# A change to a kernel

A Trainium2 kernel in raw Bass. Each change is traced through the code before it is run; then its result is given, and at the end why.

## The inputs

From the reference program:

~~~python
D_MODEL = 2048
BATCH = 1
SEQ = 256
DEPTH = 1
GRID_W = 64
CTX_LEN = 256
Q_BLOCK = 128
HEAD_DIM = 128
BRANCH_W = 512
N_BRANCHES = 4
MIX_W = N_BRANCHES * BRANCH_W
A_HEADS = 4
A_KV_HEADS = 2
B_HEADS = 4
NA_KH = 8
NA_KW = 16
C_HEADS = 4
C_KV_HEADS = 2
WINDOW = 128
D_HEADS = 4
MLA_KV_RANK = 512
MLA_NOPE = 128
MLA_ROPE = 64
MLA_V = 128
MLA_QK = MLA_NOPE + MLA_ROPE
ROPE_THETA = 10000.0
EPS = 1e-6
IN_SPLITS = (
    A_HEADS * HEAD_DIM, A_KV_HEADS * HEAD_DIM, A_KV_HEADS * HEAD_DIM, BRANCH_W,
    B_HEADS * HEAD_DIM, B_HEADS * HEAD_DIM, B_HEADS * HEAD_DIM, BRANCH_W,
    C_HEADS * HEAD_DIM, C_KV_HEADS * HEAD_DIM, C_KV_HEADS * HEAD_DIM, BRANCH_W,
    D_HEADS * MLA_QK, MLA_KV_RANK, MLA_ROPE, BRANCH_W,
)
IN_COLS = sum(IN_SPLITS)
PLE_DIM = 256
SSM_HEAD_DIM = 64
SSM_INNER = D_MODEL
SSM_HEADS = SSM_INNER // SSM_HEAD_DIM
SSM_GROUPS = 4
SSM_STATE = 128
SSM_CONV = 4
SSM_CHUNK = 128
SSM_HPG = SSM_HEADS // SSM_GROUPS
ATT_HEAD_DIM = 64
FFN_CONV = 3
def setup_inputs(seed=0):
    out = dict(first_inputs(seed))
    for name, value in second_inputs(seed + 1).items():
        if name != "x":
            out[name + "_2"] = value
    return out
def setup_inputs(seed=0):
    import zlib
    import numpy as np
    out = dict(_drawn_inputs(seed))
    spreads = {}
    factors = {'ctx': 3.539,
     'norm_g': 8.0,
     'b_ada': 8.0,
     'a_q_g': 8.0,
     'a_k_g': 8.0,
     'b_q_g': 8.0,
     'b_k_g': 8.0,
     'b_rpb': 8.0,
     'c_q_g': 8.0,
     'c_k_g': 8.0,
     'c_sink': 8.0,
     'd_q_g': 8.0,
     'd_k_g': 8.0,
     'd_kv_g': 8.0,
     'd_w_uk': 6.962,
     'attn_norm_g_2': 3.142,
     'conv_b_2': 28.072,
     'd_skip_2': 200.0,
     'ssm_norm_g_2': 37.776,
     'q_norm_g_2': 67.683,
     'k_norm_g_2': 8.0,
     'sinks_2': 200.0,
     'ffn_norm_g_2': 13.317,
     'ffn_conv_b_2': 13.267,
     'ple_norm_g_2': 200.0,
     'ple_post_g_2': 200.0}
    for name, (base, spread) in spreads.items():
        noise = np.random.default_rng([zlib.crc32(name.encode()), seed]).standard_normal(out[name].shape)
        drawn = base * np.exp(spread * noise) if base else spread * noise
        out[name] = __import__('jax').numpy.asarray(drawn.astype(out[name].dtype))
    for name, factor in factors.items():
        out[name] = (out[name] * factor).astype(out[name].dtype)
    return out
~~~

## The kernel

This version passes the check below. Parts that the changes do not touch are left out, as marked.

~~~python
from contextlib import ExitStack
import numpy as np
import concourse.bass as bass
from concourse import mybir
F32 = mybir.dt.float32
FR = mybir.dt.float32r
I32 = mybir.dt.int32
ALU = mybir.AluOpType
ACT = mybir.ActivationFunctionType
AX = mybir.AxisListType.X
P = 128
D = 2048
NT = 2
KD = D // P
# ... lines 15 to 19 left out
RING = 4
ADA_RING = 11
W = 512
A0, B0, C0, D0 = 0, 1536, 3584, 5120
CKV, DROPE, DG = 5888, 6400, 6464
JOBS1 = [(512, 512, 4, 0), (0, 512, 2, None), (1024, 512, 2, None),
# ... lines 26 to 29 left out
JOBS2 = ([(5152, 512, "T"), (5120, 32, "N")] + [(c, 512, "T") for c in range(5664, 8224, 512)]
# ... lines 31 to 77 left out
def build(nc, a, out):
    ctx = ExitStack()
    with ctx:
        BASE = 16512
        def at(name, off, shape, dt=F32):
            return nc.alloc_sbuf_tensor_at(name, list(shape), dt, offset=BASE + 4 * off)
        def sem(name):
            return ctx.enter_context(nc.semaphore(name))
# ... lines 86 to 93 stand in the diff
        SEL = at("sel", 52440, [P, 2])
        ST = at("st", 52576, [P, 632])
# ... lines 96 to 98 left out
        ADA = [at(f"ada_ring{i}", o, [P, 1024]) for i, o in enumerate(
            (24576, 25600, 26624, 37888, 38912, 39936, 40960, 41984, 49984, 48448, 47104))]
        GW = [at(f"gate_w{i}", o, [P, 1024]) for i, o in enumerate((40960, 47936))]
        GACC = [at(f"gate_acc{i}", o, [P, W]) for i, o in enumerate((41984, 48960, 22528, 25152))]
# ... lines 103 to 107 left out
        PX = at("px", 35840, [P, NT, IN1])
        PC = at("pc", 20480, [P, NT, PCW])
# ... lines 110 to 130 left out
        H = at("h", 43008, [P, NT, D])
        GATE = at("gate", 47104, [P, D])
# ... lines 133 to 139 stand in the diff
        CV = at("conv_tmp", 37888, [P, 2, 4, 256])
        CVE = at("conv_tanh", 39936, [P, 2, 4, 256])
# ... lines 142 to 149 left out
        MR = [at(f"m_ring{i}", o, [P, 4, P]) for i, o in enumerate((51032, 51544, 8192))]
        RR = [at(f"r_ring{i}", o, [P, 4, P]) for i, o in enumerate((47104, 47616, 43008, 43520))]
# ... lines 152 to 154 left out
        KC2 = at("const2", 50000, [P, 5 * P])
        FRQ = at("freq", 50640, [P, 8])
# ... lines 157 to 163 stand in the diff
        MKR = at("swa_mask_r", 42112, [P, 256], FR)
        KDUP = [at(f"k_dup{t}", o, [P, 8, P]) for t, o in enumerate((4096, 7168))]
        JUNK3 = at("junk3", 48128, [P, W])
        AG = at("acc_g", 47104, [P, 4, 256])
        AU = at("acc_u", 48128, [P, 4, 256])
        EG = at("tanh_g", 49152, [P, 4, 256])
        UX = at("up_x", 51032, [P, 4, 256])
        FC = at("ffn_cols", 50176, [P, 352])
        FROW = at("ffn_rows", 50528, [P, 3, P])
        PIN = at("p_in", 47104, [P, NT, 256])
        PXH, PXL = at("p_hi", 49152, [P, 512], FR), at("p_lo", 49664, [P, 512], FR)
# ... lines 175 to 177 left out
        bank = [ctx.enter_context(nc.psum_tensor(f"bank{i}", [P, 512], F32)) for i in range(8)]
# ... lines 179 to 196 left out
        w_in = [sem(f"w_loaded{i}") for i in range(RING)]
        hi_ready = sem("hi_ready")
        lo_ready = sem("lo_ready")
        tile_used = sem("tile_used")
# ... lines 201 to 246 left out
        g_ready, e_ready, ff_ready, ff_hi, ff_lo = (sem("ffn_g"), sem("ffn_exp"), sem("ffn_product"),
# ... lines 248 to 261 left out
        N_IN1, J_IN1 = 0, 8
        N_KV, J_KV = N_IN1 + 15 * 8, J_IN1 + 15
        N_O1, J_O1 = N_KV + 4, J_KV + 2
        N_IN2, J_IN2 = N_O1 + 32, J_O1 + 4
        N_O2, J_O2 = N_IN2 + 16 * 8 + 1, J_IN2 + 17
        N_PP, J_PP = N_O2 + 64, J_O2 + 4
        N_UP, J_UP = N_PP + 4, J_PP + 4
        N_DN, J_DN = N_UP + 22 * 8, J_UP + 22
        N_PG, J_PG = N_DN + 4 * 22, J_DN + 4
        N_END = N_PG + 32
        R_X, R_KV, R_O1, R_IN2, R_O2, R_PP, R_UP, R_PG = 0, 16, 20, 28, 36, 52, 53, 61
        TILES, LAST = [], {}
        def banks_of(j):
            return bank[0:4] if j % 2 == 0 else bank[4:8]
# ... lines 276 to 283 left out
        def kv_banks(j):
            return banks_of(j + 1)
# ... lines 286 to 298 left out
        PP_BANKS = ((0, 1), (2, 3), (0, 1), (7, 4))
        def round_bank(r):
            if r < R_O1:
                return bank[6 + r % 2]
            if R_O1 <= r < R_IN2 or R_O2 <= r < R_PP:
                return bank[(2, 4, 5)[r - R_O2] if 0 <= r - R_O2 < 3 else (2, 6, 7, 3)[r % 4]]
            return bank[((4, 5, 6, 7) if R_UP <= r < R_PG else (2, 3, 6, 7))[r % 4]]
# ... lines 306 to 325 left out
        IN1_T, KV_T, O1_T, IN2_T, O2_T, DN_T, PP_T, PG_T = (tiles_of(x) for x in
                                                            ("in1", "kv", "o1", "in2", "o2", "dn", "pp", "pg"))
        for n, (jj, g) in enumerate(IN1_ORDER):
# ... lines 329 to 331 left out
        for first, jobs in ((N_KV, KV_T), (N_O1, O1_T),
                            (N_IN2, IN2_T), (N_O2, O2_T), (N_PP, PP_T), (N_UP, [[(0, 0, 2, 0, W)] * 8] * 22),
                            (N_DN, DN_T), (N_PG, PG_T)):
# ... lines 335 to 421 left out
        def norm_rounds(gain, base=0):
# ... lines 423 to 425 left out
        def row_rounds(src, gain, base):
            return [([src[:, t, (2 * r + i) * P:(2 * r + i + 1) * P] for i in range(2) for t in range(NT)],
                     [(256 * i, 256 * i + 256, COLS[:, gain + 2 * r + i:gain + 2 * r + i + 1], None) for i in range(2)]
                     if gain is not None else [(0, 512, None, None)], base + 512 * r)
                    for r in range(src.shape[2] // 256)]
        ROUNDS = {
            R_X: [([H0N[:, t, k * P:(k + 1) * P] for t in range(NT)] + [CX[:, t, k * P:(k + 1) * P] for t in range(NT)],
                   [(256 * w, 256 * w + 256, SB[:, k, w:w + 1], BB[:, k, w:w + 1]) for w in range(2)], 512 * k)
                  for k in range(KD)],
            R_KV: [([PX[:, t, CKV + k * P:CKV + (k + 1) * P] for t in range(NT)]
# ... lines 436 to 447 stand in the diff
                if not first:
                    sp.wait_ge(lo_ready, n - (RING - 1))
                sp.dma_start(dst, src).then_inc(w_in[slot], 16)
            def load_tile(n, tile):
                w, r0, k, c, width = tile
                load(n, raw[:, n % RING, 0:k * width].rearrange("p (k n) -> p k n", k=k),
                     w[r0:r0 + k * P, c:c + width].rearrange("(k p) n -> p k n", p=P), n % RING, n < RING)
            def load_wide(n, k, slot, w, r0, col):
                load(n, raw[:, slot, :].rearrange("p (k n) -> p k n", k=2),
                     w[r0:r0 + 256, bass.ds(col, W)].rearrange("(k p) n -> p k n", p=P), slot)
            for n in range(N_ADA):
                slot = n % ADA_RING
# ... lines 460 to 463 left out
                sp.dma_start(ADA[slot][:, :].rearrange("p (k n) -> p k n", k=2),
                             ada_tile(n).rearrange("(k p) n -> p k n", p=P)).then_inc(ada_in[slot], 16)
# ... lines 466 to 474 left out
            for n in range(6, N_KV):
                jj, g = IN1_ORDER[n]
# ... lines 477 to 496 left out
            for j in range(4):
                sp.wait_ge(evac, J_PG + j + 1)
                sp.dma_start(out[0, :, j * W:(j + 1) * W].rearrange("(t p) n -> p t n", p=P),
                             H[:, :, j * W:(j + 1) * W]).then_inc(s_out, 16)
            sp.wait_ge(s_out, 64)
        @block.gpsimd
        def _(g):
# ... lines 504 to 568 left out
            g.wait_ge(tile_used, N_KV)
# ... lines 570 to 578 left out
            g.dma_start(H[:, :, :], a["x"][0].rearrange("(t p) n -> p t n", p=P)).then_inc(s_h, 16)
# ... lines 580 to 586 left out
            g.wait_ge(evac, J_IN2)
            g.dma_start(h_dram, H[:, :, :]).then_inc(s_hs, 16)
# ... lines 589 to 594 left out
            g.dma_start(H[:, :, :], h_dram).then_inc(s_h, 16)
# ... lines 596 to 605 left out
            g.wait_ge(tile_used, N_PG)
# ... lines 607 to 613 left out
        def _(act):
            own = Chain(act, a_own)
            def hi(n, slot, size, count):
                act.wait_ge(w_in[slot], count)
                if not (isinstance(n, int) and n < RING):
                    act.wait_ge(tile_used, n - (RING - 1))
                nc.scalar.activation(whi[:, slot, 0:size], raw[:, slot, 0:size], ACT.Copy).then_inc(hi_ready, 1)
# ... lines 621 to 623 left out
            def copy(dst, src):
                return nc.scalar.activation(dst, src, ACT.Copy)
            def phase(first, end, copy_out, later=None, moving=None, begin=None):
                for n in range(begin or first + 2, end + 2):
# ... lines 628 to 630 left out
                    if n - 2 in LAST:
                        act.wait_ge(tile_used, n - 1)
# ... lines 633 to 639 left out
            def one_round(first, k):
                r, (_, pieces, place) = first + k, ROUNDS[first][k]
                act.wait_ge(tr, r + 1)
                if pieces[0][3] is not None and r % 2 == 1:
                    if r >= 2:
                        act.wait_ge(xl_ready, r - 1)
                    for c0, c1, scale, shift in pieces:
                        ins = nc.scalar.activation(TMP[:, 1, c0:c1], round_bank(r)[:, c0:c1], ACT.Identity, scale=scale,
                                                   bias=shift)
                    own(ins)
# ... lines 650 to 656 stand in the diff
                        ins = nc.scalar.activation(dst, src, ACT.Copy, scale=scale)
                    else:
                        ins = nc.scalar.activation(dst, src, ACT.Identity, scale=scale, bias=shift)
                ins.then_inc(xh_ready, 1)
            def job_squares(first, junk):
                def f(j, back):
                    k = j - first
                    if back != (4 if k < 3 else 3):
                        return
                    act.wait_ge(evac, j + 1)
                    for t in range(NT):
                        ins = nc.scalar.activation(junk[:, 0:W], H[:, t, k * W:(k + 1) * W], ACT.Square,
                                                   accum_out=ST[:, 112 + 4 * t + k:113 + 4 * t + k])
                        if t == 0 or k < 3:
                            own(ins)
                    if k == 3:
                        ins.then_inc(sums, 1)
                return f
            def groups(first, todo, b0=6):
                for k, (src, dst) in enumerate(todo, first):
# ... lines 677 to 681 left out
                    copy(dst, b).then_inc(ht_copied, 1)
# ... lines 683 to 693 left out
            def copy_pt(u, buf):
# ... lines 695 to 697 left out
                copy(buf[:, u % 2, :], bank[2 + u % 2][:, :]).then_inc(pt_copied, 1)
# ... lines 699 to 719 left out
            for n in range(N_ADA):
                if n % 8 == 7:
# ... lines 722 to 725 left out
                    copy(MOD[:, j % 4, :], bank[4][:, :]).then_inc(evac, 1)
# ... lines 727 to 740 left out
            def out_in1(j):
                c, w, nt, pc = JOBS1[j - J_IN1]
# ... lines 743 to 748 left out
                for tt in range(nt):
                    dst = PX[:, tt, c:c + w] if tt < NT else PC[:, tt - NT, pc:pc + w]
# ... lines 751 to 795 left out
            act.wait_ge(tile_used, N_O1)
            out_kv(J_KV + 1)
            attend1(8, 32, True)
            def gate_rows(j):
                if j == J_O1:
                    for k in range(4):
                        act.wait_ge(s_gp, k + 1)
                        copy(GATE[:, k * W:(k + 1) * W], bank[(2, 3, 6, 7)[k]][:, :]).then_inc(s_gt, 1)
# ... lines 804 to 808 left out
            def out_in2(j):
# ... lines 810 to 813 left out
                if kind == "N":
                    copy(DTF[0:32, :], b[0][0:32, 0:256]).then_inc(dt_rows, 1)
# ... lines 816 to 821 left out
                for t in range(NT):
                    if c < 2048:
                        dst = Z[:, t, c:c + w]
                    elif c < 7200:
                        dst = Q2[:, t, c - 5152:c - 5152 + w]
                    else:
                        dst = KV2[:, t, c - 7200:c - 7200 + w]
                    ins = nc.scalar.activation(dst, b[t][:, 0:w], ACT.Copy, scale=ST[:, 40 + t:41 + t])
                ins.then_inc(evac, 1)
            def later_in2(j, back):
# ... lines 832 to 838 left out
                if j == J_IN2 and back == 4:
                    act.wait_ge(rb_ps, 1)
                    copy(RB[:, :], bank[2][:, 0:256]).then_inc(rb_ready, 1)
# ... lines 842 to 880 left out
            def states_step(i):
# ... lines 882 to 889 left out
                if i in (22, 23):
                    for k in (2 * i - 44, 2 * i - 43):
                        act.wait_ge(st_ps, k + 1)
                        copy(PREV[:, k * W:(k + 1) * W], bank[(2, 3, 6, 7)[k]][:, :]).then_inc(st_ready, 1)
# ... lines 894 to 900 left out
            def qk_copy(k):
                act.wait_ge(ht, HT_Q + k + 1)
                b = bank[4 + k % 2][:, :].rearrange("p (a c) -> p a c", a=2)
                if k < 8:
                    copy(Q_GROUPS[k][1], b).then_inc(ht_copied, 1)
                else:
                    g = k - 8
                    copy(KT2[:, 2 * g:2 * g + 2, :], b).then_inc(ht_copied, 1)
# ... lines 909 to 924 left out
            for b in range(16):
# ... lines 926 to 939 left out
                if b == 11:
                    act.wait_ge(z_done, 4)
                    copy(IDR[:, :], ID[:, :])
                    copy(MKR[:, 0:256], KC2[:, 0:256]).then_inc(s_mr, 1)
# ... lines 944 to 949 left out
            for u in range(32, 56):
                if u + 1 < 56:
                    prob2(u + 1)
                if u not in PT_BY_DVE:
                    copy_pt(u, PT2)
                if u < 36:
                    y_square(u - 28)
            def later_o2(j, back):
                job_squares(J_O2, JUNK)(j, back)
                if j == J_O2 and back == 5:
                    one_round(R_PP, 0)
            def out_pp(j):
                b, c = PP_BANKS[j - J_PP], (j - J_PP) * W
                act.wait_ge(tile_used, N_PP + j - J_PP + 1)
                for t in range(NT):
                    ins = copy(PE_[:, t, c:c + W], bank[b[t]][:, :])
                ins.then_inc(evac, 1)
            phase(N_O2, N_PP, lambda j: None, later_o2, R_O2)
            split(N_PP + 2)
            job_squares(J_O2, JUNK)(J_O2 + 3, 3)
            split(N_PP + 3)
            out_pp(J_PP)
            split(N_UP)
            out_pp(J_PP + 1)
            split(N_UP + 1)
            one_round(R_UP, 0)
            one_round(R_UP, 1)
            out_pp(J_PP + 2)
            out_pp(J_PP + 3)
            GB, UB = banks_of(J_UP), banks_of(J_UP + 1)
            def low_half(b4, used):
                act.wait_ge(tile_used, used)
# ... lines 982 to 984 left out
            for n in range(N_UP + 2, N_UP + 16):
# ... lines 986 to 990 left out
                if n == N_UP + 15:
                    act.wait_ge(g_ready, 1)
                    nc.scalar.activation(EG[:, :, :], AG[:, :, :], ACT.Tanh, scale=0.5).then_inc(e_ready, 1)
            with act.Fori(0, 10) as i:
                for k in range(16):
                    n = N_UP + 16 + k
                    hi(i * 16 + n, n % RING, 1024, i * 64 + 16 * (n // RING + 1))
                    if k == 1:
                        act.wait_ge(g_ready, i + 1)
# ... lines 1000 to 1006 stand in the diff
                    if k == 15:
                        act.wait_ge(g_ready, i + 2)
                        act.wait_ge(ff_lo, i + 1)
                        nc.scalar.activation(EG[:, :, :], AG[:, :, :], ACT.Tanh, scale=0.5).then_inc(e_ready, 1)
            for n in range(N_DN, N_DN + 9):
                split(n)
# ... lines 1013 to 1019 stand in the diff
                    if back in (5, 7):
                        one_round(R_PG, 2 * (j - J_DN) + (back - 5) // 2)
            phase(N_DN + 2, N_PG, lambda j: None, later_dn, begin=N_DN + 9)
            job_squares(J_DN, JUNK3)(J_DN + 3, 3)
            for n in range(N_PG + 2, N_PG + 5):
                split(n)
            one_round(R_PG, 6)
            one_round(R_PG, 7)
# ... lines 1028 to 1044 left out
        def _(dve):
            own = Chain(dve, v_own)
            tt_, ts_, stt = nc.vector.tensor_tensor, nc.vector.tensor_scalar, nc.vector.scalar_tensor_tensor
            def lo(n, slot, size):
                dve.wait_ge(hi_ready, n + 1)
                tt_(wlo[:, slot, 0:size], raw[:, slot, 0:size], whi[:, slot, 0:size].bitcast(F32),
                    ALU.subtract).then_inc(lo_ready, 1)
# ... lines 1052 to 1054 left out
            def phase(first, end, copy_out=None, later=None, moving=None, begin=None):
                for n in range(begin or first + 2, end + 2):
# ... lines 1057 to 1063 left out
                    if copy_out and n - 2 in LAST:
                        dve.wait_ge(tile_used, n - 1)
# ... lines 1066 to 1072 left out
            def one_round(first, k):
                r, (_, pieces, place) = first + k, ROUNDS[first][k]
                dve.wait_ge(xh_ready, r + 1)
                if pieces[0][3] is not None and r % 2 == 0:
                    if r >= 2:
                        dve.wait_ge(xl_ready, r - 1)
                    for c0, c1, scale, shift in pieces:
                        ins = ts_(TMP[:, r % 2, c0:c1], round_bank(r)[:, c0:c1], scale, shift, ALU.mult, ALU.add)
                    own(ins)
                if pieces[0][3] is not None:
# ... lines 1083 to 1091 stand in the diff
                    else:
                        ins = stt(lo_, src, scale, hi_, ALU.mult, ALU.subtract)
# ... lines 1094 to 1216 left out
            def negmax(u, nh, width, scale, masked, nsink):
# ... lines 1218 to 1227 left out
                tt_(MX[:, u % 4, 0:nh], NM[:, u % 4, 0:nh], nsink, ALU.subtract).then_inc(nm_ready, 1)
# ... lines 1229 to 1286 left out
            def later_in1(j, back):
                jj = j - J_IN1
# ... lines 1289 to 1341 left out
            c, w, nt, pc = JOBS1[J_KV - 1 - J_IN1]
            dve.wait_ge(tile_used, N_KV)
            dve.wait_ge(evac, J_KV - 1)
            for tt in range(nt):
                dst = PX[:, tt, c:c + w] if tt < NT else PC[:, tt - NT, pc:pc + w]
# ... lines 1347 to 1375 left out
            dve.wait_ge(tile_used, N_O1)
# ... lines 1377 to 1399 left out
            def dt_part(back):
                if back == 3:
                    dve.wait_ge(s_t5, 9 * 16)
                    dve.wait_ge(evac, J_IN2 + 2)
# ... lines 1404 to 1517 left out
            def states_step(i):
                if i == 3:
                    dve.wait_ge(s_cs, 1)
                    own(nc.vector.tensor_copy(CS, bank[2][:, 0:96]))
                    tt_(DL, CS[:, 64:96], CS[:, 0:32], ALU.subtract).then_inc(s_dt_v, 1)
# ... lines 1523 to 1606 left out
                def f(j):
                    c = (j - first) * W
                    for t in range(NT):
                        h = H[:, t, c:c + W]
                        ins = tt_(h, banks_of(j)[t][:, :], h, ALU.add)
                    ins.then_inc(evac, 1)
# ... lines 1613 to 1651 left out
            def after_up(pair, part):
# ... lines 1653 to 1656 left out
                if part == 4:
                    dve.wait_ge(e_ready, pair + 1)
                    own(stt(EG[:, :, :], EG[:, :, :], 1.0, AG[:, :, :], ALU.add, ALU.mult))
                if part == 5:
                    stt(EG[:, :, :], EG[:, :, :], 0.5, AU[:, :, :], ALU.mult, ALU.mult).then_inc(ff_ready, 1)
# ... lines 1662 to 1669 stand in the diff
                    return
                conv3(AG, pair * 4, part)
# ... lines 1672 to 1674 left out
            GB, UB = banks_of(J_UP), banks_of(J_UP + 1)
# ... lines 1676 to 1682 left out
            with dve.Fori(0, 10) as i:
                own.loop(i, 15)
                for k in range(16):
                    n = N_UP + 16 + k
                    lo(i * 16 + n, n % RING, 1024)
# ... lines 1688 to 1694 stand in the diff
            split(N_DN)
            split(N_DN + 1)
            after_up(10, -1)
            for part in range(6):
# ... lines 1699 to 1705 stand in the diff
            phase(N_DN + 2, N_PG, add_h(J_DN), later_dn, begin=N_DN + 9)
            for n in range(N_PG + 2, N_PG + 5):
                split(n)
            one_round(R_PG, 6)
            one_round(R_PG, 7)
            def out_pg(j):
                c = (j - J_PG) * W
                if j == J_PG:
# ... lines 1714 to 1719 left out
                dve.wait_ge(se_exp, 10 + j - J_PG)
                own(stt(SG[:, :, :], SG[:, :, :], 1.0, PE_[:, :, c:c + W], ALU.add, ALU.mult))
                stt(H[:, :, c:c + W], SG[:, :, :], 0.5, H[:, :, c:c + W], ALU.mult, ALU.add).then_inc(evac, 1)
            phase(N_PG, N_END, out_pg, begin=N_PG + 5)
        @block.tensor
        def _(pe):
            mm = nc.tensor.matmul
# ... lines 1727 to 1760 stand in the diff
                for r in ((0, 1, 2) if k == 0 else (k + 2,)):
                    if first in (R_O1, R_O2) and r < 3:
                        continue
                    if first == R_O1 and r == 6:
                        pe.wait_ge(o_done, 32)
                    if first == R_O2 and r == 5:
                        pe.wait_ge(o_done, 56)
                    if r < len(ROUNDS[first]):
                        one_round(first, r, normalized)
                if k < len(ROUNDS[first]):
# ... lines 1771 to 1777 stand in the diff
                    if j >= 2:
                        pe.wait_ge(evac, j - 1)
                    last = sum(t[2] for t in job) - 1
                    k0 = 0
                    for t in job:
                        if moving is not None:
                            met_rounds(moving, n - first, normalized)
                        if n == N_IN2 + 3:
                            pe.wait_ge(evac, J_IN2)
                            one_round(R_IN2, 6)
                            one_round(R_IN2, 7)
                        if N_IN2 <= n < N_IN2 + 8:
                            pe.wait_ge(xl_ready, R_IN2 + n - N_IN2 + 1)
                        if n == N_PG + 3:
                            pe.wait_ge(evac, J_PG)
                            one_round(R_PG, 6)
                            one_round(R_PG, 7)
                        if N_PG <= n < N_PG + 8:
                            pe.wait_ge(xl_ready, R_PG + n - N_PG + 1)
                        if n in IN2_ROUND:
                            if IN2_ROUND[n] == 0:
                                pe.wait_ge(s_gt, 4)
                            pe.wait_ge(evac, J_O1 + 1 + IN2_ROUND[n] // 2)
                            one_round(R_IN2, IN2_ROUND[n])
                        if NZ <= n < N_O2:
                            states_step(n - NZ)
                        if n == 8 * 13:
                            pe.wait_ge(s_gcols, 1)
# ... lines 1806 to 1817 stand in the diff
                            pe.wait_ge(s_ones, 1)
                            pe.wait_ge(gw_used, 32)
                            for k in range(KD):
                                ins = mm(bank[7][:, 2 * k:2 * k + 2], GACC[k // 4][:, (k % 4) * P:(k % 4 + 1) * P], ONES,
                                         start=True, stop=True)
                            ins.then_inc(s_gc, 1)
                        if n == N_O1 + 8:
                            for k in range(KD):
# ... lines 1826 to 1829 left out
                        if n in PG_ROUND:
                            pe.wait_ge(evac, J_DN + 1 + PG_ROUND[n] // 2)
# ... lines 1832 to 1850 left out
            def one_round(first, k, normalized=None):
# ... lines 1852 to 1856 left out
                if normalized is not None and (r - first) % 2 == 0:
                    pe.wait_ge(xn_ready, normalized + (r - first) // 2 + 1)
# ... lines 1859 to 1886 left out
            def mod_columns(i):
                pe.wait_ge(evac, 2 * i + 2)
                for k in range(4 * i, 4 * i + 4):
                    for w in range(2):
                        ins = mm(bank[5][:, 256 + 32 * w + 2 * k:258 + 32 * w + 2 * k], MOD[:, (2 * i + 1 - w) % 4,
                                 (k % 4) * P:(k % 4 + 1) * P], SEL[:, 0:2], start=True, stop=True)
                ins.then_inc(s_modc, 1)
# ... lines 1894 to 1900 stand in the diff
                if n % 8 == 0 and j >= 1:
                    pe.wait_ge(evac, j)
                pe.wait_ge(ada_in[slot], 16 * (n // ADA_RING + 1))
                for c in range(2):
                    k = 2 * (n % 8) + c
                    q = 32 * (k % 4)
                    ins = mm(bank[4][q:q + 32, :], CT32[:, k, :], ADA[slot][:, c * W:(c + 1) * W],
                             start=k < 4, stop=k >= KD - 4)
# ... lines 1909 to 1930 left out
            in1_tile(7)
            pe.wait_ge(evac, J_IN1)
# ... lines 1933 to 1939 stand in the diff
                    pe.wait_ge(ex_done, u - 1)
                if u in GROUPS_BY:
                    pe.wait_ge(ht_copied, GROUPS_BY[u])
                j = h * KVH[m] // 4
                ins = mm(bank[u % 2][:, :], QTS[m][:, h, t * P:(t + 1) * P], key_cols(m, j), start=True,
                         stop=m != "D")
                if m == "D":
                    ins = mm(bank[u % 2][:, :], QTRD[0:64, h, t * P:(t + 1) * P], KTR[0:64, j, :], start=False,
# ... lines 1948 to 1958 left out
            def attend1(first, end, begun=False):
# ... lines 1960 to 1965 left out
                for u in range(first, end):
# ... lines 1967 to 1969 left out
                    if u == 9:
                        pe.wait_ge(s_uv, 1)
                        pe.wait_ge(evac, J_O1)
# ... lines 1973 to 1992 left out
            pe.wait_ge(xl_ready, R_O1)
            for n in range(N_KV, N_O1):
# ... lines 1995 to 1997 left out
                if n == N_KV + 3:
                    pe.wait_ge(hd_ready, 2)
# ... lines 2000 to 2015 stand in the diff
                if b in SEG_BY_ACT:
                    pe.wait_ge(seg_in_a, by_act)
# ... lines 2018 to 2021 left out
                mm(bank[b % 4][:, :], SLT, RR[b % 4][:, :, :].rearrange("p h l -> p (h l)"), start=True,
# ... lines 2023 to 2040 left out
            def states_step(i):
                if i == 1:
                    pe.wait_ge(s_dt_v, 2)
                    pe.wait_ge(evac, J_IN2 + 12)
                    for t in range(NT):
                        mm(bank[2][:, 32 * t:32 * t + 32], TRI, ADT[:, t, :], start=True, stop=True)
                    mm(bank[2][:, 64:96], ONE, ADT[:, 0, :], start=True, stop=True).then_inc(s_cs, 1)
                if i == 4:
                    pe.wait_ge(evac, J_IN2 + 13)
# ... lines 2050 to 2062 left out
                if i in (21, 24):
                    for k in range(4):
# ... lines 2065 to 2071 left out
                        else:
                            if k == 0:
                                pe.wait_ge(st_ready, 4)
                            mm(bank[(2, 3, 6, 7)[k]][:, :], XBB[:, 4 + k, P:2 * P], PREV[:, k * W:(k + 1) * W],
                               start=True, stop=True).then_inc(yo_ps, 1)
                if i == 31:
                    pe.wait_ge(yo_done, 4)
# ... lines 2079 to 2085 stand in the diff
                pe.wait_ge(m_ready, b + 1)
                if b % 2 == 0 and b >= 4:
                    pe.wait_ge(y_out, b // 2 - 1)
                for i in range(4):
                    c = 64 * ((h0 + i) % 8)
                    ins = mm(bank[6 + (b // 2) % 2][:, c:c + 64], m_ring(b)[:, i, :],
# ... lines 2092 to 2098 left out
                if 4 <= b < 10:
                    for k in (2 * b - 8, 2 * b - 7):
                        if k == 0:
                            pe.wait_ge(evac, J_O2)
# ... lines 2103 to 2127 left out
            for u in range(32, 56):
# ... lines 2129 to 2133 left out
                if u == 55:
                    pe.wait_ge(y_scaled, 8)
# ... lines 2136 to 2142 stand in the diff
            ins.then_inc(s_fct, 1)
            def project_p(k):
# ... lines 2145 to 2152 stand in the diff
                project_p(k)
            one_round(R_UP, 0, 2)
            one_round(R_UP, 1, 2)
            pe.wait_ge(s_fcc, 1)
            project_p(3)
            def up_job(j, n, counted):
                pe.wait_ge(evac, counted(j - 1, 2))
                for g in range(8):
                    if j == J_UP:
                        if g == 1:
                            pe.wait_ge(evac, J_UP)
                        if 1 <= g <= 3:
                            one_round(R_UP, 2 * g, 2)
# ... lines 2166 to 2180 stand in the diff
    nc = bacc.Bacc("TRN2", target_bir_lowering=False, num_devices=1)
    shapes = {"w_ada": (D, 3 * D), "w_in": (D, IN1), "w_out": (D, D), "d_w_uk": (512, 512), "d_w_uv": (512, 512),
# ... lines 2183 to 2199 left out
~~~

## The check

Each version is built for the chip and then run in the instruction-level simulator with its race detector on. The run must end, and the outputs must be finite and agree with the reference within bounds. A version can fail by a data race, a semaphore race, a deadlock, NaN or inf, wrong values, a read of memory that it has not written, or a refusal by the build. The simulator fills memory that was never written with NaN and refuses most reads of bytes that still belong to an earlier tile.

## Change 1, to the kernel above

~~~diff
--- before.py
+++ after.py
@@ -86,8 +86,12 @@
         raw = at("raw", 0, [P, RING, 1024])
         whi = at("whi", 4096, [P, RING, 1024], FR)
         wlo = at("wlo", 8192, [P, RING, 1024], FR)
-        XHL = at("xhl", 12288, [P, 2, 15360], FR)
-        XH, XL = XHL[:, 0, :], XHL[:, 1, :]
+        XH, XL = at("xhl_high", 12288, [P, 8192], FR), at("xhl_low", 27648, [P, 8192], FR)
+        XP_IN2 = at("xhl_pairs_in2", 16384, [P, KD, 2, 256], FR)
+        XP_UP = at("xhl_pairs_up", 12288, [P, KD, 2, 256], FR)
+        XH_O2, XL_O2 = at("xhl_high_o2", 12288, [P, 8192], FR), at("xhl_low_o2", 20480, [P, 8192], FR)
+        XH_DN, XL_DN = at("xhl_high_dn", 20480, [P, 11264], FR), at("xhl_low_dn", 31744, [P, 11264], FR)
+        XH_PG, XL_PG = at("xhl_high_pg", 12288, [P, 4096], FR), at("xhl_low_pg", 16384, [P, 4096], FR)
         TMP = at("tmp", 51032, [P, 2, 512])
         ID = at("ident", 52056, [P, P])
         COLS = at("cols", 52184, [P, 256])
@@ -133,7 +137,7 @@
         XN = at("xn", 20480, [P, NT, D])
         JUNK = at("junk", 24576, [P, D])
         Z = at("z", 12288, [P, NT, D])
-        Q2 = at("q2", 20480, [P, NT, D])
+        Q2 = at("q2", 31744, [P, NT, D])
         KV2 = at("kv2", 24576, [P, NT, 1024])
         XBX, XBB = at("xbc_x", 27648, [P, 16, 256]), at("xbc_bc", 35840, [P, 8, 256])
         RB = at("root_rows", 47360, [P, 256])
@@ -157,7 +161,7 @@
         XDEC = at("x_dec", 39936, [P, D])
         PREV = at("prev_t", 29696, [P, D])
         QT2 = at("qt2", 16384, [P, 16, 256])
-        KT2 = at("kt2", 31744, [P, 8, 256])
+        KT2 = at("kt2", 22528, [P, 8, 256])
         PR2 = at("probs2", 35840, [P, 2, 512])
         PT2 = at("probs_t2", 36864, [P, 2, 512])
         IDR = at("ident_r", 41984, [P, P], FR)
@@ -436,12 +440,19 @@
                     + [PC[:, t, 2048 + k * P:2048 + (k + 1) * P] for t in range(NT)],
                     [(0, 512, COLS[:, 104 + k:105 + k], None)], 512 * k) for k in range(4)],
             R_O1: row_rounds(O1, None, 0),
-            R_IN2: row_rounds(H, 16, 4096),
+            R_IN2: row_rounds(H, 16, 0),
             R_O2: row_rounds(Y, 64, 0) + row_rounds(Q2, None, 4096),
             R_UP: norm_rounds(32),
             R_PG: row_rounds(H, 48, 0),
             R_PP: row_rounds(PIN, None, 0),
         }
+        def halves(first, lo, hi):
+            if first in (R_IN2, R_UP):
+                pairs = XP_IN2 if first == R_IN2 else XP_UP
+                k, c = lo // 256, lo % 256
+                return pairs[:, k, 0, c:c + hi - lo], pairs[:, k, 1, c:c + hi - lo]
+            xh, xl = {R_O2: (XH_O2, XL_O2), R_PP: (PXH, PXL), R_PG: (XH_PG, XL_PG)}.get(first, (XH, XL))
+            return xh[:, lo:hi], xl[:, lo:hi]
         @block.sync
         def _(sp):
             def load(n, dst, src, slot, first=False):
@@ -650,7 +661,7 @@
                     copy(XH[:, place:place + 512], TMP[:, 1, :]).then_inc(xh_ready, 1)
                     return
                 for c0, c1, scale, shift in pieces:
-                    dst, src = (PXH if first == R_PP else XH)[:, place + c0:place + c1], round_bank(r)[:, c0:c1]
+                    dst, src = halves(first, place + c0, place + c1)[0], round_bank(r)[:, c0:c1]
                     if scale is None:
                         ins = copy(dst, src)
                     elif shift is None:
@@ -1000,7 +1011,7 @@
                         low_half(UB, i * 16 + (N_UP + 16))
                     if k == 8:
                         act.wait_ge(ff_ready, i + 1)
-                        copy(XH[:, bass.ds(i * 1024 + 4096, 1024)].rearrange("p (c t) -> p c t", c=4),
+                        copy(XH_DN[:, bass.ds(i * 1024, 1024)].rearrange("p (c t) -> p c t", c=4),
                              EG[:, :, :]).then_inc(ff_hi, 1)
                     if k == 9:
                         low_half(GB, i * 16 + (N_UP + 24))
@@ -1013,7 +1024,7 @@
                 if n == N_DN + 1:
                     low_half(UB, N_DN)
             act.wait_ge(ff_ready, 11)
-            copy(XH[:, 14336:15360].rearrange("p (c t) -> p c t", c=4), EG[:, :, :]).then_inc(ff_hi, 1)
+            copy(XH_DN[:, 10240:11264].rearrange("p (c t) -> p c t", c=4), EG[:, :, :]).then_inc(ff_hi, 1)
             def later_dn(j, back):
                 if j < J_DN + 3:
                     job_squares(J_DN, JUNK3)(j, back)
@@ -1083,9 +1094,9 @@
                     tt_(XL[:, place:place + 512], TMP[:, r % 2, :], XH[:, place:place + 512].bitcast(F32),
                         ALU.subtract).then_inc(xl_ready, 1)
                     return
-                xh, xl = (PXH, PXL) if first == R_PP else (XH, XL)
                 for c0, c1, scale, _ in pieces:
-                    lo_, hi_ = xl[:, place + c0:place + c1], xh[:, place + c0:place + c1].bitcast(F32)
+                    hi_, lo_ = halves(first, place + c0, place + c1)
+                    hi_ = hi_.bitcast(F32)
                     src = round_bank(r)[:, c0:c1]
                     if scale is None:
                         ins = tt_(lo_, src, hi_, ALU.subtract)
@@ -1662,8 +1673,8 @@
             def low_product(pair, place):
                 dve.wait_ge(ff_hi, pair + 1)
                 sl = bass.ds(place, 1024) if not isinstance(place, int) else slice(place, place + 1024)
-                tt_(XL[:, sl].rearrange("p (c t) -> p c t", c=4), EG[:, :, :],
-                    XH[:, sl].bitcast(F32).rearrange("p (c t) -> p c t", c=4), ALU.subtract).then_inc(ff_lo, 1)
+                tt_(XL_DN[:, sl].rearrange("p (c t) -> p c t", c=4), EG[:, :, :],
+                    XH_DN[:, sl].bitcast(F32).rearrange("p (c t) -> p c t", c=4), ALU.subtract).then_inc(ff_lo, 1)
             def after_gate(pair, part):
                 if part == -1:
                     whole(GB, 6 + 2 * pair + 1)
@@ -1688,7 +1699,7 @@
                     if 1 <= k <= 7:
                         after_up(i, k - 2)
                     if k == 8:
-                        low_product(i, i * 1024 + 4096)
+                        low_product(i, i * 1024)
                     if 9 <= k <= 13:
                         after_gate(i + 1, k - 10)
             own.leave(10)
@@ -1699,7 +1710,7 @@
                 split(N_DN + 2 + part)
                 after_up(10, part)
             split(N_DN + 8)
-            low_product(10, 14336)
+            low_product(10, 10240)
             def later_dn(j, back):
                 if j < J_DN + 3 and back in (5, 7):
                     one_round(R_PG, 2 * (j - J_DN) + (back - 5) // 2)
@@ -1727,34 +1738,41 @@
             def tile(n, slot, body):
                 pe.wait_ge(lo_ready, n + 1)
                 body().then_inc(tile_used, 1)
-            def token_major(b4, nt, t, k0, last, stride, base, width, slot, xh=XH, xl=XL, c0=0):
+            def columns(xh, xl, stride):
+                def f(k, tt):
+                    o = k * stride + tt * P
+                    return xh[:, o:o + P], xl[:, o:o + P]
+                return f
+            X_IN1, X_O1, X_O2 = columns(XH, XL, 512), columns(XH, XL, 256), columns(XH_O2, XL_O2, 256)
+            X_PP, X_DN, X_PG = columns(PXH, PXL, 256), columns(XH_DN, XL_DN, 256), columns(XH_PG, XL_PG, 256)
+            def X_IN2(k, tt):
+                return XP_IN2[:, k, 0, tt * P:(tt + 1) * P], XP_IN2[:, k, 1, tt * P:(tt + 1) * P]
+            def token_major(b4, nt, t, k0, last, x, width, slot, c0=0):
                 for c in range(c0, t):
                     k = k0 + c
                     wh = whi[:, slot, c * width:(c + 1) * width]
                     wl = wlo[:, slot, c * width:(c + 1) * width]
                     for tt in range(nt):
-                        o = base + k * stride + tt * P
-                        for i, (x, w) in enumerate(((xl, wh), (xh, wh), (xh, wl))):
-                            ins = mm(b4[tt][:, 0:width], x[:, o:o + P], w, start=k == 0 and i == 0,
-                                     stop=k == last and i == 2)
+                        xh, xl = x(k, tt)
+                        for i, (s, w) in enumerate(((xl, wh), (xh, wh), (xh, wl))):
+                            ins = mm(b4[tt][:, 0:width], s, w, start=k == 0 and i == 0, stop=k == last and i == 2)
                 return ins
-            def feature_major(b4, t, k0, last, slot, base=0):
+            def feature_major(b4, t, k0, last, slot, pairs):
                 for c in range(t):
                     k = k0 + c
                     for f in range(4):
                         o = c * W + f * P
-                        mm(b4[f][:, :].rearrange("p (s n) -> p s n", s=2), whi[:, slot, o:o + P],
-                           XHL[:, :, base + k * 256:base + (k + 1) * 256], start=k == 0, stop=False)
+                        mm(b4[f][:, :], whi[:, slot, o:o + P], pairs[:, k, :, :].rearrange("p s n -> p (s n)"),
+                           start=k == 0, stop=False)
                     for f in range(4):
                         o = c * W + f * P
-                        ins = mm(b4[f][:, 256:512], wlo[:, slot, o:o + P],
-                                 XH[:, base + k * 256:base + (k + 1) * 256], start=False, stop=k == last)
+                        ins = mm(b4[f][:, 256:512], wlo[:, slot, o:o + P], pairs[:, k, 0, :], start=False,
+                                 stop=k == last)
                 return ins
-            def narrow(b, slot, base):
+            def narrow(b, slot, pairs):
                 for k in range(KD):
-                    for i, (w, x) in enumerate(((whi, XL), (whi, XH), (wlo, XH))):
-                        ins = mm(b[0:32, 0:256], w[:, slot, 32 * k:32 * k + 32],
-                                 x[:, base + k * 256:base + (k + 1) * 256],
+                    for i, (w, s) in enumerate(((whi, 1), (whi, 0), (wlo, 0))):
+                        ins = mm(b[0:32, 0:256], w[:, slot, 32 * k:32 * k + 32], pairs[:, k, s, :],
                                  start=k == 0 and i == 0, stop=k == KD - 1 and i == 2)
                 return ins
             def met_rounds(first, k, normalized):
@@ -1771,7 +1789,7 @@
                     pe.wait_ge(xl_ready, first + k + 1)
             PG_ROUND = {N_DN + 22 * (k // 2 + 1) + 3 + 2 * (k % 2): k for k in range(6)}
             IN2_ROUND = {N_O1 + 8 * (k // 2 + 1) + 3 + 2 * (k % 2): k for k in range(6)}
-            def jobs(first, j0, tiles, stride, base=0, kinds=None, nts=None, moving=None, normalized=None):
+            def jobs(first, j0, tiles, x, kinds=None, nts=None, moving=None, normalized=None):
                 n = first
                 for jj, job in enumerate(tiles):
                     j = j0 + jj
@@ -1806,12 +1824,12 @@
                         if j == J_DN and k0 == 40:
                             pe.wait_ge(ff_lo, 11)
                         if kinds and kinds[jj] == "N":
-                            tile(n, n % RING, lambda: narrow(banks_of(j)[0], n % RING, base))
+                            tile(n, n % RING, lambda: narrow(banks_of(j)[0], n % RING, XP_IN2))
                         elif kinds and kinds[jj] == "F":
-                            tile(n, n % RING, lambda: feature_major(banks_of(j), t[2], k0, last, n % RING, base))
+                            tile(n, n % RING, lambda: feature_major(banks_of(j), t[2], k0, last, n % RING, XP_IN2))
                         else:
                             tile(n, n % RING, lambda: token_major(banks_of(j), nts[jj] if nts else NT, t[2], k0, last,
-                                                                  stride, base, t[4], n % RING))
+                                                                  x, t[4], n % RING))
                         k0 += t[2]
                         n += 1
                         if n == 8 * 9 + 2:
@@ -1894,7 +1912,7 @@
             def in1_tile(n):
                 jj, g = IN1_ORDER[n]
                 pe.wait_ge(xl_ready, R_X + 2 * g + 2)
-                tile(n, n % RING, lambda: token_major(banks_of(J_IN1 + jj), JOBS1[jj][2], 2, 2 * g, KD - 1, 512, 0, 512,
+                tile(n, n % RING, lambda: token_major(banks_of(J_IN1 + jj), JOBS1[jj][2], 2, 2 * g, KD - 1, X_IN1, 512,
                                                       n % RING))
             for n in range(N_ADA):
                 j, slot = n // 8, n % ADA_RING
@@ -1933,7 +1951,7 @@
             pe.wait_ge(s_bb, 4)
             for n in range(8, 16):
                 in1_tile(n)
-            jobs(16, J_IN1 + 2, IN1_T[2:], 512, 0, nts=[j[2] for j in JOBS1[2:]])
+            jobs(16, J_IN1 + 2, IN1_T[2:], X_IN1, nts=[j[2] for j in JOBS1[2:]])
             def scores1(u):
                 m, h, t = UNITS1[u]
                 if u >= 2:
@@ -2000,16 +2018,16 @@
                     pe.wait_ge(evac, J_KV + 1)
                     groups(4, GROUPS1[4:10], 2)
                 if n < N_KV + 3:
-                    tile(n, n % RING, lambda: token_major(kv_banks(j), 4, 2, 2 * g, 3, 512, 0, 512, n % RING))
+                    tile(n, n % RING, lambda: token_major(kv_banks(j), 4, 2, 2 * g, 3, X_IN1, 512, n % RING))
                     continue
                 pe.wait_ge(lo_ready, n + 1)
-                token_major(kv_banks(j), 4, 1, 2 * g, 3, 512, 0, 512, n % RING)
+                token_major(kv_banks(j), 4, 1, 2 * g, 3, X_IN1, 512, n % RING)
                 scores1(8)
                 scores1(9)
-                token_major(kv_banks(j), 4, 2, 2 * g, 3, 512, 0, 512, n % RING, c0=1).then_inc(tile_used, 1)
+                token_major(kv_banks(j), 4, 2, 2 * g, 3, X_IN1, 512, n % RING, c0=1).then_inc(tile_used, 1)
             attend1(8, 32, True)
             pe.wait_ge(o_done, 31)
-            jobs(N_O1, J_O1, O1_T, 256, moving=R_O1)
+            jobs(N_O1, J_O1, O1_T, X_O1, moving=R_O1)
             TRI, SLT, ONE = KC2[:, 256:384], KC2[:, 384:512], KC2[:, 512:640]
             def seg(b):
                 by_act = sum(a <= b for a in SEG_BY_ACT)
@@ -2079,7 +2097,7 @@
                     pe.wait_ge(evac, J_O2 - 1)
                     for b in range(4):
                         seg(b)
-            jobs(N_IN2, J_IN2, IN2_T, 256, 4096, kinds=[j[2] for j in JOBS2])
+            jobs(N_IN2, J_IN2, IN2_T, X_IN2, kinds=[j[2] for j in JOBS2])
             pe.wait_ge(xd_ready, 2)
             for b in range(16):
                 t, h0 = b // 8, 4 * (b % 8)
@@ -2136,7 +2154,7 @@
                     for k in range(3):
                         one_round(R_O2, k)
             values2(55)
-            jobs(N_O2, J_O2, O2_T, 256, moving=R_O2)
+            jobs(N_O2, J_O2, O2_T, X_O2, moving=R_O2)
             pe.wait_ge(s_fc, 64)
             for k, n in enumerate((128, 128, 96)):
                 ins = nc.tensor.transpose(bank[7][:, k * P:k * P + n], FROW[0:n, k, :], ID[0:n, 0:n])
@@ -2145,8 +2163,7 @@
                 n = N_PP + k
                 if k == 2:
                     pe.wait_ge(evac, J_PP + 1)
-                tile(n, n % RING, lambda: token_major([bank[i] for i in PP_BANKS[k]], NT, 2, 0, 1, 256, 0, W, n % RING,
-                                                      PXH, PXL))
+                tile(n, n % RING, lambda: token_major([bank[i] for i in PP_BANKS[k]], NT, 2, 0, 1, X_PP, W, n % RING))
             pe.wait_ge(xl_ready, R_PP + 1)
             pe.wait_ge(evac, J_PP - 1)
             for k in range(3):
@@ -2166,15 +2183,15 @@
                             one_round(R_UP, 2 * g + 1, 2)
                         pe.wait_ge(xl_ready, R_UP + g + 1)
                     tile(counted(n + g, 16), (n + g) % RING,
-                         lambda: feature_major(banks_of(j), 2, 2 * g, KD - 1, (n + g) % RING))
+                         lambda: feature_major(banks_of(j), 2, 2 * g, KD - 1, (n + g) % RING, XP_UP))
             for half in range(2):
                 up_job(J_UP + half, N_UP + 8 * half, lambda x, per: x)
             with pe.Fori(0, 10) as i:
                 for half in range(2):
                     up_job(J_UP + 2 + half, N_UP + 16 + 8 * half, lambda x, per: i * per + x)
             pe.wait_ge(ff_lo, 10)
-            jobs(N_DN, J_DN, DN_T, 256, 4096)
-            jobs(N_PG, J_PG, PG_T, 256)
+            jobs(N_DN, J_DN, DN_T, X_DN)
+            jobs(N_PG, J_PG, PG_T, X_PG)
 def kernel(**inputs):
     import concourse.bacc as bacc
     from concourse.bass_utils import run_bass_kernel_spmd
~~~

### Trace

1. The hunks in order.
 - Buffers: `XHL` goes. XH becomes 12288..20480 and XL 27648..35840. New are XP_IN2 16384..24576, XP_UP 12288..20480, XH_O2 12288..20480, XL_O2 20480..28672, XH_DN 20480..31744, XL_DN 31744..43008, XH_PG 12288..16384 and XL_PG 16384..20480.
 - Q2 moves from 20480 to 31744..35840, and KT2 from 31744 to 22528..24576.
 - R_IN2 place base goes from 4096 to 0, and `halves` picks the destination per phase.
 - ACT and DVE `one_round` use `halves`. The FFN product copies use XH_DN/XL_DN with base 0 (last pair 10240).
 - PE: `token_major` takes an accessor. `feature_major` and `narrow` take a pairs tensor. All callers are adapted.
 - No semaphore or PSUM bank changes.

2. Do the accessors preserve the operands? X_IN1 reads `k * 512 + tt * 128`, as before with base 0. `feature_major` reads `pairs[:, k, :, :]` flattened: 2×256 adjacent words, high half first, into all 512 columns of the bank. The low weights then go to `b4[f][:, 256:512]` with `pairs[:, k, 0, :]`. Columns 0:256 hold w_hi·x_hi and 256:512 hold w_hi·x_lo + w_lo·x_hi, the same split as before. `narrow` passes (whi,1), (whi,0), (wlo,0), matching (XL, XH, XH). The operands are SBUF with the partition in dim 0, and the output is at most one bank, so they are legal.

3. Do the writers match? Gained `row_rounds` give pieces (0,256) and (256,512) at place 512r. For R_IN2, r=0: lo=0 gives k=0 and lo=256 gives k=1. For the last round, r=7, places 3584 and 3840 give k=14 and 15. Each slice has width 256 and offset c=0. The body of `norm_rounds` is left out, so its piece widths cannot be read. The R_X branch with a shift still writes XH/XL directly at up to 7680+512=8192, the new size exactly.

4. Phase in1/kv/o1: R_X fills XH 12288..20480 and XL 27648..35840, the former addresses. PC starts at 20480 and PX at 35840, with no overlap. R_O1 takes 4096 words of each: 12288..16384 and 27648..31744.

5. Phase in2: XP_IN2 is written from the O1 jobs on, with round 0 at tile N_O1+11. Does it hit O1's operands? XH's used part ends at 16384 and XL's starts at 27648, so neither is touched. GACC[2] at 22528 is read by the gate column matmuls, which the `s_gc` lines place before the `N_O1 + 8` point. During in2 the outputs are Z 12288..16384, Q2 31744..35840 and KV2 24576..26624. XBX ends at 31744 and XBB starts at 35840. None meets XP_IN2, which stays live through the last in2 job. The old low half at 31744 is no longer used, so Q2 may be written there. The address of O1 is not printed.

6. After in2: QT2 16384..20480 and KT2 22528..24576 fall inside dead XP_IN2. Q2 now occupies KT2's former bytes, so KT2's move is needed. PREV 29696..31744 ends where Q2 begins.

7. Could R_O2 rounds destroy KT2? Rounds 0 to 2 are issued before `values2(55)` finishes. They write XL_O2 words 0..1536, i.e. 20480..22016, below 22528. Round 4 is the first to write at 22528. It is transposed within the O2 jobs, behind the scores on PE, and the DVE write follows xh_ready, itself behind `tr`. KT2 is safe. KV2 at 24576 is first overwritten by round 8, also after `values2(55)`.

8. What else lies in XL_O2's upper half, 24576..28672, while the O2 jobs run? `JUNK = at("junk", 24576, [P, D])` was not moved. The phase is `phase(N_O2, N_PP, lambda j: None, later_o2, R_O2)`, and `later_o2` calls `job_squares(J_O2, JUNK)(j, back)`. This executes `nc.scalar.activation(junk[:, 0:W], H[...], ACT.Square, ...)`, writing words 24576..25088. In XL_O2 these are words 4096..4608: k=16 (4096..4352) and k=17 (4352..4608). Before the change O2's low half was 27648..35840 and its high half 12288..20480, so 24576 was free.

9. Are k=16 and 17 still needed then? N_PP = N_O2+64 gives four jobs of 16 tiles, two k each, so k runs 0..31 in every job. R_O2 has 8 Y rounds and 8 Q2 rounds, all made during job 0. Nothing rewrites them for jobs 1 to 3. Round 8 wrote k=16 and 17 once.

10. Timing, first trip: the squares for k=0 wait `evac, j + 1`, so job 0 has been evacuated and its reads are over. The ACT then overwrites 24576..25088 with H² and later issues the high split for tile N_O2+24. PE's tile N_O2+24 (job 1, k=16,17) waits `lo_ready, n + 1`, which follows that tile's hi_ready. The Trainium skill describes the ScalarE queue as strict FIFO, and the kernel's last-instruction increments cover earlier ACT writes the same way. So the overwrite lies between job 0's read and job 1's read.

11. Middle trip: the squares for job 1 come after its evacuation, before job 2's tile 8. Job 2 reads squares of H columns 512..1024. Last trip: job 3 reads the squares of columns 1024..1536. The final `job_squares(...)(J_O2 + 3, 3)` follows all O2 reads and does no harm.

12. Size of the effect: `(xl, wh)` is meant to add a small rounding residue of Q2's transposed values. For two of 32 k-blocks it adds H² times the high weights instead. H² is finite and nonnegative and much larger than a residue. Output columns 512..2048 of the second residual are corrupted, and that feeds the norm, FFN and output.

13. Remaining places. XN 20480..24576 is the norm input for R_UP. It depends on the sums of all four O2 jobs, after PE's reads of XL_O2. XP_UP 12288..20480 is disjoint from XN. XH_DN pair 0 at 20480 overwrites XN only in the loop's first trip, after R_UP's rounds. The last pair ends at 10240+1024=11264, the buffer's size. X_DN covers 44 k-blocks × 256 = 11264. XH_PG/XL_PG reuse XP_UP's bytes while the down jobs read from 20480 up, so they are disjoint. JUNK3 48128 used in the down phase is outside all of these.

14. Weighing: the only printed conflict is JUNK inside XL_O2. It occurs on every schedule and is ordered by evac before it and by hi_ready/lo_ready after it. That makes deterministic corruption likelier than a reported race. The bytes are written and finite, so neither NaN nor an unwritten read is expected. The forecast is wrong values, first appearing in O2 job 1.

Verdict before the run: it gives wrong values (chance of passing: 4 in 100).

### Result

The version read memory that it had not written, or went out of bounds.

~~~text
RuntimeError: Attempt to read data for sbuf tensor xhl_low_o2_57 (id: 14) accessed memory that's potentially conflicting with
  - junk_117 (line 83, 
~~~

## Trying a fix

Step 8 found it: `junk_117` is JUNK at 24576, `xhl_low_o2_57` is XL_O2. The simulator refuses job 1's read of the squares' bytes before values are compared; the rest of the message is cut. The squares need 512 words outside both O2 halves: 28672 upward, which the old low half held.

~~~diff
--- before.py
+++ after.py
@@ -137,4 +137,5 @@
         XN = at("xn", 20480, [P, NT, D])
         JUNK = at("junk", 24576, [P, D])
+        JUNK_O2 = at("junk_o2", 28672, [P, W])
         Z = at("z", 12288, [P, NT, D])
         Q2 = at("q2", 31744, [P, NT, D])
@@ -967,5 +968,5 @@
                     y_square(u - 28)
             def later_o2(j, back):
-                job_squares(J_O2, JUNK)(j, back)
+                job_squares(J_O2, JUNK_O2)(j, back)
                 if j == J_O2 and back == 5:
                     one_round(R_PP, 0)
@@ -978,5 +979,5 @@
             phase(N_O2, N_PP, lambda j: None, later_o2, R_O2)
             split(N_PP + 2)
-            job_squares(J_O2, JUNK)(J_O2 + 3, 3)
+            job_squares(J_O2, JUNK_O2)(J_O2 + 3, 3)
             split(N_PP + 3)
             out_pp(J_PP)
~~~

The new scratch, 28672..29184, starts where XL_O2 ends and lies below Q2 at 31744. The old low half held these words throughout O2, so no unmoved live tensor should be there, and evac orders the squares after job 0. No count changes. The main risk is a second fault hidden by this stop: the moved pairs and down or gate halves may meet `PE_`, whose address is left out. Chance of passing: 72 in 100.

The patched version passed the check.

The run confirms that moving both O2 square outputs to 28672..29184 clears the refusal and brings the outputs within bounds; the patched version was not run on a chip. It cures the fault, adds no order and keeps the change whole, for 512 words of space. The cause's "job 1's read" comes from the code, since the message names no job. The forecast's risk about `PE_` was a guess at left-out lines.

## Why change 1 failed

The deciding rule comes from the check's text: the simulator refuses most reads of bytes that still belong to an earlier tile. That it also holds between tensors placed by hand, and for bytes that are finite and ordered, is inferred from the message and the code. Before the change, the O2 halves were 12288..20480 and 27648..35840, on either side of the scratch. A chip would be harmed too, by the code's own addresses: squares of H would be multiplied in place of residues in jobs 1 to 3 (not run).

The trace in hindsight. The trace reached the real cause in steps 8 to 11: its addresses, k=16 and 17, and tile N_O2+24 all recount correctly. Step 14 went wrong with "The bytes are written and finite, so neither NaN nor an unwritten read is expected." It took ordered, finite bytes to be readable without objection, and so forecast a failure at the comparison. The check states that the simulator "refuses most reads of bytes that still belong to an earlier tile". Applied to the read in step 10, that sentence gives a refusal before any output is compared. Step 12's numerical effect describes what would follow on a chip, not what the check meets first. The patched version passed, which agrees with step 14's finding that this was the only conflict in the printed lines.

Step 9 has a small slip: "all made during job 0" is inexact, since the loop `for k in range(3)` with `one_round(R_O2, k)` stands before the O2 jobs. That does not alter the finding.

To carry over. When an operand buffer is moved among tensors allocated at fixed overlapping addresses, compare its new range with every other tensor written during its life, scratch outputs included. If a read under one name meets bytes last written under another, forecast this simulator's refusal, which meets most such reads, before wrong values.
